# A change to a kernel

A Trainium2 kernel in Tile. Each change is traced through the code before it is run; then its result is given, and at the end why.

## The inputs

From the reference program:

~~~python
D_MODEL = 1024
BATCH = 1
SEQ = 256
DEPTH = 2
D_MIX = D_MODEL
D_RG = D_MIX // 2
RG_BLOCKS = 8
RG_BLOCK_W = D_RG // RG_BLOCKS
CONV_W = 4
RG_C = 8.0
GLA_HEADS = 4
GLA_VD = D_MIX - D_RG
GLA_KD = GLA_VD // 2
GLA_DK = GLA_KD // GLA_HEADS
GLA_DV = GLA_VD // GLA_HEADS
GLA_RANK = 16
GLA_TAU = 16.0
GLA_CHUNK = 64
D_IN = 2 * D_RG + 2 * GLA_KD + 2 * GLA_VD + GLA_RANK
D_FF = 2816
N_EXPERTS = 8
TOP_K = 2
N_DENSE = (DEPTH + 1) // 2
N_MOE = DEPTH // 2
EPS = 1e-6
DEPTH_2 = 1
GRID_W = 64
CTX_LEN = 256
HEAD_DIM = 64
A_HEADS = 4
R_HEADS = 4
R_DK = 64
R_DV = 128
A_QK = A_HEADS * 2 * HEAD_DIM
A_V = A_HEADS * 2 * HEAD_DIM
R_QK = R_HEADS * R_DK
R_V = R_HEADS * R_DV
D_IN_2 = 2 * A_QK + A_V + 2 * R_QK + 2 * R_V
D_MIX_2 = A_V + R_V
Q_BLOCK = 128
RET_CHUNK = 128
ROPE_BASE = 10000.0
N_EXPERTS_2 = 64
N_GROUPS = 8
TOPK_GROUPS = 4
TOP_K_2 = 8
D_EXPERT = D_MODEL // 4
D_SHARED = D_MODEL // 4
ROUTED_SCALE = 2.5
MOE_BLOCK = 128
NORM_EPS = 1e-6
_drawn_inputs = setup_inputs
def setup_inputs(seed=0):
    out = dict(first_inputs(seed))
    for name, value in second_inputs(seed + 1).items():
        if name != "x":
            out[name + "_2"] = value
    return out
def setup_inputs(seed=0):
    import zlib
    import numpy as np
    out = dict(_drawn_inputs(seed))
    spreads = {}
    factors = {'rg_ba': 31.975,
     'rg_bx': 6.36,
     'lambda_q2_2': 3.128,
     'lambda_k2_2': 8.0,
     'dattn_norm_g_2': 3.303,
     'ret_norm_g_2': 3.69}
    for name, (base, spread) in spreads.items():
        noise = np.random.default_rng([zlib.crc32(name.encode()), seed]).standard_normal(out[name].shape)
        drawn = base * np.exp(spread * noise) if base else spread * noise
        out[name] = __import__('jax').numpy.asarray(drawn.astype(out[name].dtype))
    for name, factor in factors.items():
        out[name] = (out[name] * factor).astype(out[name].dtype)
    return out
~~~

## The kernel

This version passes the check below. Parts that the changes do not touch are left out, as marked.

~~~python
import numpy as np
from contextlib import ExitStack
import concourse.bass as bass
import concourse.tile as tile
from concourse import mybir
F32 = mybir.dt.float32
F32R = mybir.dt.float32r
I32 = mybir.dt.int32
U32 = mybir.dt.uint32
AF = mybir.ActivationFunctionType
OP = mybir.AluOpType
AX = mybir.AxisListType
PSUM = bass.MemoryType.PSUM
# ... lines 14 to 45 left out
def _ccols():
    o = 0
    for name, n in (("id", 128), ("tri", 128), ("ones", 128), ("iota", 128), ("causal", 64), ("lt8", 64),
# ... lines 49 to 53 left out
def _consts():
# ... lines 55 to 60 left out
    put("ones", np.ones((128, 128)))
    put("tri", (p[:, None] < p[None, :]).astype(np.float32))
    put("iota", np.broadcast_to(p[None], (128, 128)))
    put("causal", ((p[:, None] % 64) <= p[None, :64]).astype(np.float32))
    lt = (np.arange(8)[None, :] < np.arange(8)[:, None]).astype(np.float32)
    put("lt8", np.broadcast_to(lt.reshape(1, 64), (128, 64)))
# ... lines 67 to 73 left out
    put("cap", np.broadcast_to(cap[None], (128, 64)))
    return c
def _consts2():
    p = np.arange(128, dtype=np.float32)
    rel = p[None, :] - p[:, None]
    one = np.ones((128, 1), np.float32)
# ... lines 80 to 82 left out
def _rope():
    f32 = np.float32
    t = np.arange(256)
    rows = (t // 64).astype(f32)
    cols = (t % 64).astype(f32)
    inv = np.power(f32(10000.0), -np.arange(16, dtype=f32) / f32(16)).astype(f32)
    ang = np.stack([rows[:, None] * inv, cols[:, None] * inv], 1).astype(f32)
# ... lines 90 to 109 left out
def layout(I):
    I = {k: np.asarray(v) for k, v in I.items()}
# ... lines 112 to 152 left out
    A["fg"] = np.stack([np.broadcast_to(I["final_g"], (128, 1024)),
                        np.broadcast_to(I["final_norm_g_2"], (128, 1024))])
# ... lines 155 to 175 left out
    put("ret", np.concatenate([np.broadcast_to(v[None], (64, 4)) for v in (rf, rb)]))
    put("dg", I["dattn_norm_g_2"].reshape(128, 1))
    put("rg", I["ret_norm_g_2"].reshape(128, 1))
    put("rbias", np.broadcast_to(I["router_bias_2"].reshape(1, 64), (128, 64)))
    put("retb", np.broadcast_to(np.concatenate([rf, rb])[None], (128, 8)))
    A["lq"] = np.broadcast_to(np.concatenate([I[n + "_2"].reshape(64) for n in
# ... lines 182 to 195 left out
        self.k, self.order, self.at = k, [], 0
# ... lines 197 to 259 left out
class K:
    def __init__(self, ctx, tc, I, out, dbg=None, stop=None):
        self.ctx, self.tc, self.nc, self.I, self.out = ctx, tc, tc.nc, I, out
        self.dbg, self.stop = dbg or {}, stop
        nc = tc.nc
        self.V, self.S, self.G, self.T = nc.vector, nc.scalar, nc.gpsimd, nc.tensor
# ... lines 266 to 281 left out
    def split(self, w, eng=None):
        hi = self.sb.tile([128, 1024], F32R, name="whi", tag="whi", bufs=NSPLIT)
        lo = self.sb.tile([128, 1024], F32R, name="wlo", tag="wlo", bufs=NSPLIT)
        self.S.copy(hi, w)
# ... lines 286 to 289 left out
    def mm3(self, out, x, w, start, stop):
        mm = self.T.matmul
        mm(out, x[0], w[0], start=start, stop=False, skip_group_check=True)
        mm(out, x[0], w[1], start=False, stop=False, skip_group_check=True)
        mm(out, x[1], w[0], start=False, stop=stop, skip_group_check=True)
    def fill(self, n=1, other=1):
        while self.fillers and (n > 0 and self.ring.can_get() if self.fillers[0][0] else other > 0):
            weights, f = self.fillers.pop(0)
            f()
            n -= weights
            other -= not weights
    def setup(self, pp):
        nc, sb, V, S = self.nc, self.sb, self.V, self.S
        I = self.I
        self.par = sb.tile([128, NPAR], F32, name="par")
        nc.scalar.dma_start(self.par, I["par"])
        lq = pp.tile([128, 4, 64], F32, name="lq")
        nc.scalar.dma_start(lq, I["lq"].rearrange("p (a b) -> p a b", a=4))
        self.x = sb.tile([128, 2, 1024], F32, name="x")
        nc.scalar.dma_start(self.x, I["x"].rearrange("(t p) d -> p t d", p=128))
        self.cst = sb.tile([128, NCST], F32, name="cst")
        nc.scalar.dma_start(self.cst, I["cst"])
        self.mhalf = sb.tile([128, 8], F32, name="mhalf")
        V.memset(self.mhalf, -0.5)
        self.cT = []
        for k, src in enumerate((("c",), ("c2", "cc"))):
            t = sb.tile([128, 8, 32], F32, name="cT%d" % k)
            a = sb.tile([128, 8 * len(src)], F32, name="cs%d" % k)
            for j, n in enumerate(src):
                S.activation(out=a[:, 8 * j:8 * j + 8], in_=self.p(n), func=AF.Silu)
                w = 32 // len(src)
                V.tensor_copy(t[:, :, j * w:(j + 1) * w],
                              a[:, 8 * j:8 * j + 8].unsqueeze(2).broadcast_to([128, 8, w]))
            self.cT.append(t)
        self.ident = self.c("id")
        self.ones = self.c("ones")
        n = 20
        lo = PAR["lam"][0]
        v = self.par[:, lo:lo + n]
        t = [pp.tile([128, n], F32, name="sp%d" % i) for i in range(7)]
        nv, al, e, s, s2, a, m = t
        V.tensor_scalar(out=nv, in0=v, scalar1=-1.0, scalar2=None, op0=OP.mult)
        V.tensor_tensor(out=al, in0=v, in1=nv, op=OP.max)
        S.activation(out=e, in_=al, func=AF.Exp, scale=-1.0)
        V.tensor_scalar(out=a, in0=e, scalar1=2.0, scalar2=None, op0=OP.add)
        V.reciprocal(out=s, in_=a)
        V.tensor_tensor(out=s, in0=s, in1=e, op=OP.mult)
        V.tensor_tensor(out=s2, in0=s, in1=s, op=OP.mult)
        V.tensor_scalar(out=a, in0=s2, scalar1=1.0 / 17, scalar2=1.0 / 15, op0=OP.mult, op1=OP.add)
        for k in (13, 11, 9, 7, 5, 3, 1):
            V.tensor_tensor(out=a, in0=a, in1=s2, op=OP.mult)
            V.tensor_scalar(out=a, in0=a, scalar1=1.0 / k, scalar2=None, op0=OP.add)
        V.tensor_tensor(out=a, in0=a, in1=s, op=OP.mult)
        V.tensor_scalar(out=m, in0=nv, scalar1=0.0, scalar2=None, op0=OP.max)
        self.sp = sb.tile([128, n], F32, name="sp")
        V.scalar_tensor_tensor(out=self.sp, in0=a, scalar=2.0, in1=m, op0=OP.mult, op1=OP.add)
        self.sp2 = sb.tile([128, 8], F32, name="sp2")
        V.tensor_scalar(out=self.sp2, in0=self.sp[:, :8], scalar1=2.0, scalar2=None, op0=OP.mult)
        self.nsp4 = sb.tile([128, 8], F32, name="nsp4")
        V.tensor_scalar(out=self.nsp4, in0=self.sp[:, :8], scalar1=-4.0, scalar2=None, op0=OP.mult)
        self.lg = sb.tile([128, 12], F32, name="lg")
        V.tensor_scalar(out=self.lg, in0=self.sp[:, 8:20], scalar1=-1.0, scalar2=None, op0=OP.mult)
        self.rbh = sb.tile([128, 16], F32, name="rbh")
        lo = PAR["rb0"][0]
        V.tensor_scalar(out=self.rbh, in0=self.par[:, lo:lo + 16], scalar1=0.5, scalar2=None, op0=OP.mult)
        self.gnh = sb.tile([128, 4], F32, name="gnh")
        lo = PAR["gn0"][0]
        V.tensor_scalar(out=self.gnh[:, 0:2], in0=self.par[:, lo:lo + 2], scalar1=0.5, scalar2=None, op0=OP.mult)
        V.tensor_scalar(out=self.gnh[:, 2:3], in0=self.p("dg"), scalar1=0.8, scalar2=None, op0=OP.mult)
        V.tensor_scalar(out=self.gnh[:, 3:4], in0=self.p("rg"), scalar1=0.5, scalar2=None, op0=OP.mult)
        pr = pp.tile([128, 2, 64], F32, name="lpr")
        V.tensor_tensor(out=pr, in0=lq[:, 0:2], in1=lq[:, 2:4], op=OP.mult)
        l2 = pp.tile([128, 2], F32, name="l2")
        V.reduce_sum(out=l2, in_=pr, axis=AX.X)
        S.activation(out=l2, in_=l2, func=AF.Exp)
        self.nlam = sb.tile([128, 1], F32, name="nlam")
        V.tensor_tensor(out=self.nlam, in0=l2[:, 1:2], in1=l2[:, 0:1], op=OP.subtract)
        lam_init = 0.8 - 0.6 * float(np.exp(-0.3 * 0))
        V.tensor_scalar(out=self.nlam, in0=self.nlam, scalar1=-lam_init, scalar2=None, op0=OP.add)
    def ada_piece(self, st, b, i, al):
        T, sb, l = self.T, self.sb, st["l"]
        k0, n = ADA[b]
        if b == 0 and i == 0:
            st["bada"] = sb.tile([12, 512], F32, name="bada", tag="bada", bufs=1)
            self.nc.scalar.dma_start(st["bada"], self.I["bada"][l])
            st["mod"] = sb.tile([128, 32], F32, name="mod%d" % l, tag="mod", bufs=2)
        if i == 0:
# ... lines 377 to 392 stand in the diff
        pt = al([128, 4, 128])
        for j in range(4):
            T.transpose(pt[:, j, :], rows[:, 128 * j:128 * j + 128], self.ident)
        v = pt.rearrange("p j (g r) -> p g j r", r=32)
        m = st["mod"][:, 8 * b:8 * b + 16]
        nm = ((("mix0", "mix1", "g1"), ("ffn0", "ffn1", "g2"))[b // 2])[l]
        V.tensor_copy(m.rearrange("p (g j) -> p g j", g=4), v[:, :, :, 0])
        mods = [("12"[b // 2], m)]
        if b == 0 and l == 2:
            mc = sb.tile([128, 16], F32, name="modc")
            V.tensor_copy(mc.rearrange("p (g j) -> p g j", g=4), v[:, :, :, 16])
            mods.append(("c", mc))
        for k, m in mods:
            A = st["A" + k] = sb.tile([128, 8], F32, name="A" + k, tag="A" + k, bufs=1 if k == "c" else 2)
            V.scalar_tensor_tensor(out=A, in0=m[:, 8:16], scalar=1.0, in1=self.p(nm), op0=OP.add, op1=OP.mult)
            st["B" + k] = m[:, 0:8]
    def ada_gate(self, st, b, al, j):
        nm = "gm" if b == 1 else "gf"
# ... lines 411 to 417 stand in the diff
            return pool.tile(shape, F32, name="ada", tag=tag, bufs=bufs)
        def al2(shape):
            ps, tag, bufs = self.spare
            return ps.tile(shape, F32, name="ada", tag=tag, bufs=bufs)
        jobs, rest = [], []
        for st, b in todo:
            for i in range(2 * ADA[b][1]):
                jobs.append((True, lambda st=st, b=b, i=i: self.ada_piece(st, b, i, al)))
                if rest and i % 2 == 0:
                    jobs.append(rest.pop(0))
            while rest:
                jobs.append(rest.pop(0))
            if b % 2 == 0:
                rest = [(False, lambda st=st, b=b: self.ada_cols(st, b, al2))]
            else:
                rest = [(False, lambda st=st, b=b, j=j: self.ada_gate(st, b, al2, j)) for j in range(2)]
        return jobs + rest
    def rms(self, v, n):
        r = self.sb.tile([128, 8], F32, name="rstd", tag="rstd", bufs=2)
        self.G.tensor_tensor(out=r[:, :n], in0=v, in1=self.mhalf[:, :n], op=OP.pow)
        return r
    def msq(self):
        return self.sb.tile([128, 8], F32, name="msq", tag="msq", bufs=4)
    def norm(self, x, xn, ss=None, junk=None, raws=0):
        V, S = self.V, self.S
        v = self.msq()
        if ss is None:
            ss = self.msq()
            sq = [xn[:, 0], xn[:, 1]] if junk is None else junk
            S.activation(out=sq[0], in_=x[:, 0], func=AF.Square, scale=1.0 / 32, accum_out=ss[:, 0:1])
            V.scalar_tensor_tensor(out=sq[1], in0=x[:, 1], scalar=1.0 / 1024, in1=x[:, 1], op0=OP.mult, op1=OP.mult, accum_out=ss[:, 1:2])
            V.tensor_scalar(out=v[:, 0:2], in0=ss[:, 0:2], scalar1=EPS, scalar2=None, op0=OP.add)
        else:
            V.scalar_tensor_tensor(out=v[:, 0:2], in0=ss[:, 0:4:2], scalar=EPS, in1=ss[:, 1:4:2], op0=OP.add, op1=OP.add)
        r = self.rms(v[:, 0:2], 2)
        self.ring.early(1, raws, self.G)
        self.scaled(x, xn, r)
    def scaled(self, x, xn, r):
        V, S = self.V, self.S
        S.activation(out=xn[:, 0, 0:512], in_=x[:, 0, 0:512], func=AF.Copy, scale=r[:, 0:1])
        V.tensor_scalar(out=xn[:, 1], in0=x[:, 1], scalar1=r[:, 1:2], scalar2=None, op0=OP.mult)
        S.activation(out=xn[:, 0, 512:1024], in_=x[:, 0, 512:1024], func=AF.Copy, scale=r[:, 0:1])
    def act_tiles(self):
        hi = self.sb.tile([128, 8, 256], F32R, name="acth", tag="acth", bufs=2)
        lo = self.sb.tile([128, 8, 256], F32R, name="actl", tag="actl", bufs=2)
        return hi, lo
    def put(self, ps, A, B, hi, lo, on_act):
        V, S = self.V, self.S
        n = ps.shape[-1]
        t = self.sb.tile([128, 2, 256], F32, name="putt", tag="putt", bufs=3)[:, 0, :n]
        if on_act:
            S.activation(out=t, in_=ps, func=AF.Identity, bias=B, scale=A)
            S.copy(hi, t)
        else:
            S.activation(out=hi, in_=ps, func=AF.Identity, bias=B, scale=A)
            V.tensor_scalar(out=t, in0=ps, scalar1=A, scalar2=B, op0=OP.mult, op1=OP.add)
        return lambda: V.tensor_tensor(out=lo, in0=t, in1=hi.bitcast(F32), op=OP.subtract)
    def flip_xn(self, xn, ps, tags, dp):
        tag, bufs = tags[dp]
        b = ps.tile([128, 2, 256], F32, name="tps", tag=tag, bufs=bufs)
        for t in range(2):
            for k in range(2):
                d = 2 * dp + k
                self.T.transpose(b[:, k, 128 * t:128 * t + 128], xn[:, t, 128 * d:128 * d + 128], self.ident)
        return b
    def to_T(self, xn, A, B, ps, tags, banks=None):
        hi, lo = self.act_tiles()
        V, S = self.V, self.S
        if banks is None:
            banks = [self.flip_xn(xn, ps, tags, dp) for dp in range(4)]
        tt = {}
        def scaled(dp):
            b = banks[dp]
            t = tt[dp] = self.sb.tile([128, 2, 256], F32, name="putt", tag="putt", bufs=3)
            for k in range(2):
                d = 2 * dp + k
                if dp % 2 == 0:
                    S.activation(out=t[:, k], in_=b[:, k], func=AF.Identity, bias=B[:, d:d + 1], scale=A[:, d:d + 1])
                else:
                    V.tensor_scalar(out=t[:, k], in0=b[:, k], scalar1=A[:, d:d + 1], scalar2=B[:, d:d + 1], op0=OP.mult, op1=OP.add)
        def parts(dp):
            c = slice(2 * dp, 2 * dp + 2)
            S.copy(hi[:, c], tt[dp])
# ... lines 501 to 512 left out
    def proj_T(self, h, ps, w2s=None, after=()):
        for g in range(2):
            wh, wl = w2s[g] if w2s is not None else self.granule()
            for ct in range(2):
                for k in range(4):
# ... lines 518 to 521 left out
                    for i, (a, b) in enumerate(((wh, 0), (wh, 1), (wl, 0))):
                        mm(out, a[:, o:o + 128], h[b][:, d, :], start=(g == 0 and ct == 0 and k == 0 and i == 0),
                           stop=(g == 1 and k == 3 and i == 2), skip_group_check=True)
# ... lines 525 to 535 left out
    def proj_tok256(self, h, ps, w2s, after=()):
        for g in range(2):
            wh, wl = w2s[g]
            for k in range(4):
                d = 4 * g + k
                for t in range(2):
# ... lines 542 to 544 left out
                    for i, (a, b) in enumerate(((0, wh), (0, wl), (1, wh))):
                        mm(ps[:, t, :], x[a], b[:, o:o + 256], start=(d == 0 and t == 0 and i == 0),
                           stop=(d == 7 and i == 2), skip_group_check=True)
# ... lines 548 to 583 left out
    def mixer(self, l, st, h, jobs):
        nc, V, S, T, sb, I = self.nc, self.V, self.S, self.T, self.sb, self.I
        flat = "p a b -> p (a b)"
        with self.pool("mx") as mp, self.pool("mxp", PSUM) as ps:
# ... lines 588 to 601 left out
            for j in range(2):
                b = bank([128, 2, 256], "y")
                self.proj_T(h, b)
                S.copy(up[:, 2 * j:2 * j + 2, 3:259], b)
# ... lines 606 to 608 left out
            S.copy(fh, wfl)
            V.tensor_tensor(out=fl, in0=wfl, in1=fh.bitcast(F32), op=OP.subtract)
            b = bank([128, 512], "t")
            for d in range(8):
                for i, (a, k) in enumerate(((fh, 0), (fh, 1), (fl, 0))):
                    T.matmul(b[:16, :256], a[:, 16 * d:16 * d + 16], h[k][:, d, :], start=(d == 0 and i == 0),
                             stop=(d == 7 and i == 2), skip_group_check=True)
            fT = mp.tile([16, 256], F32, name="fT")
            S.copy(fT, b[:16, :256])
# ... lines 618 to 664 left out
            S.copy(k, bk)
# ... lines 666 to 671 left out
            V.tensor_tensor(out=d1, in0=cs, in1=cs[:, :, 31:32].broadcast_to([128, 8, 64]), op=OP.subtract)
# ... lines 673 to 680 left out
            V.tensor_tensor(out=d2, in0=cs, in1=cs[:, :, 63:64].broadcast_to([128, 8, 64]), op=OP.subtract)
# ... lines 682 to 695 left out
            for t in range(2):
                S.copy(v[:, t], pv[t])
            self.fill(2)
            sps = [bank([128, 2, 2, 64], "y") for _ in range(2)]
            for n in range(4):
                r, t = (n % 2) * 64, n // 2
                for hd in range(4):
                    hb = (hd % 2) * 64
                    T.matmul(sps[hd % 2][r:r + 64, t, hd // 2, :], kl[hb:hb + 64, 4 * (hd // 2) + n, :],
                             q[hb:hb + 64, hd // 2, 64 * n:64 * n + 64], start=True, stop=True, skip_group_check=True)
            kps = bank([128, 2, 256], "t")
            for t in range(2):
                for ct in range(2):
                    T.transpose(kps[:, t, 128 * ct:128 * ct + 128], k[:, ct, 128 * t:128 * t + 128], self.ident)
# ... lines 710 to 719 left out
            for par in range(2):
                for r in (0, 64):
                    V.copy_predicated(out=sT[r:r + 64, :, par, r:r + 64],
                                      mask=mask[r:r + 64].unsqueeze(1).broadcast_to([64, 4, 64]),
                                      data=sps[par][r:r + 64].rearrange("p a b c -> p (a b) c"))
            ket = mp.tile([128, 2, 256], F32, name="ket", tag="zA")
            S.copy(ket, kps)
# ... lines 727 to 742 left out
            for n in range(3):
                r, t = (n % 2) * 64, n // 2
                for hd in range(4):
                    hb = (hd % 2) * 64
                    T.matmul(ups[n % 2][hb:hb + 64, n // 2, hd // 2, :], ket[r:r + 64, t, 64 * hd:64 * hd + 64],
                             v[r:r + 64, t, 128 * hd:128 * hd + 128], start=True, stop=True, skip_group_check=True)
# ... lines 749 to 752 left out
            S.copy(stt[:, 0], ups[0][:, 0])
# ... lines 754 to 760 left out
            for j in range(2):
                c = slice(2 * j, 2 * j + 2)
                V.tensor_tensor(out=hs[:, c], in0=hs[:, c], in1=gl[:, c], op=OP.mult)
                S.copy(cat[0][:, c], hs[:, c])
# ... lines 765 to 774 left out
            for t in range(2):
                for hd in range(4):
                    T.matmul(po[t][:, 128 * hd:128 * hd + 128], sT[:, 2 * t + hd // 2, hd % 2, :], v[:, t, 128 * hd:128 * hd + 128],
                             start=True, stop=False, skip_group_check=True)
                    for n in (2 * t, 2 * t + 1):
                        if n:
                            r = (n % 2) * 64
                            T.matmul(po[t][r:r + 64, 128 * hd:128 * hd + 128], qin[:, hd // 2, hd % 2, 64 * n:64 * n + 64],
                                     stt[:, n - 1, hd // 2, :], start=False, stop=n % 2 == 1, skip_group_check=True)
# ... lines 784 to 802 left out
    def head_norm(self, sq, po, sg, mult=True):
# ... lines 804 to 812 left out
        for t in range(2):
            src = sg[:, t] if mult else po[t]
            V.tensor_tensor(out=sg[:, t].rearrange("p (a b) -> p a b", a=4), in0=src.rearrange("p (a b) -> p a b", a=4),
                            in1=r[:, 4 * t:4 * t + 4].unsqueeze(2).broadcast_to([128, 4, 128]), op=OP.mult)
    def heads_T(self, ps, src, gain, cat, tags):
        V, S, T = self.V, self.S, self.T
        for j in range(2):
            b = ps.tile([128, 2, 256], F32, name="hT", tag=tags[j][0], bufs=tags[j][1])
            for i in range(2):
                for t in range(2):
                    c = 2 * j + i
                    T.transpose(b[:, i, 128 * t:128 * t + 128], src[:, t, 128 * c:128 * c + 128], self.ident)
# ... lines 825 to 829 left out
    def ffn(self, h, nu, ps, finish, pool, nfill, tbufs, mid={}):
        V, S, T = self.V, self.S, self.T
        y = [[ps.tile([128, 512], F32, name="fy", tag="y", bufs=4) for _ in range(2)] for _ in range(2)]
        pend = None
        def second(u, G):
            b = ps.tile([128, 2, 2, 128], F32, name="gT", tag="t", bufs=tbufs)
            for f in range(2):
                for t in range(2):
                    T.transpose(b[:, f, t], G[t][:, 128 * f:128 * f + 128], self.ident)
# ... lines 839 to 841 left out
            S.copy(gh, bf)
# ... lines 843 to 891 left out
    def gather_jobs(self, mp, ps, blocks, moe):
        V, S, T = self.V, self.S, self.T
# ... lines 894 to 908 left out
        def turned():
# ... lines 910 to 912 left out
            for j in range(nb):
                for t in range(2):
                    T.transpose(b[:, j, t], Pf[:, t, 128 * j:128 * j + 128], self.ident)
            PT = mp.tile([128, 2, 2, 128], F32R, name="PT", tag="PT", bufs=3)
            S.copy(PT[:, :nb], b[:, :nb])
            gp = ps.tile([128, 2], F32, name="gp", tag="t", bufs=2)
            for j, blk in enumerate(blocks):
                o = 0
                for col, n in blk:
                    for t in range(2):
                        T.matmul(gp[o:o + n, j:j + 1], Pf[:, t, 128 * j + o:128 * j + o + n], gate[:, t, col:col + 1],
                                 start=t == 0, stop=t == 1, skip_group_check=True)
                    o += n
            gs = mp.tile([128, 2], F32, name="gs", tag="gs", bufs=2)
            S.copy(gs[:, :nb], gp[:, :nb])
# ... lines 928 to 942 left out
        def part(d):
# ... lines 944 to 946 left out
            for t in range(2):
                for xx in (xnh, xnl):
                    T.matmul(b, xx[:, t, 128 * d:128 * d + 128], R["P"][:, t, :n], start=i == 0, stop=i == 3,
                             skip_group_check=True)
# ... lines 951 to 964 left out
    def experts(self, groups, nu, moe, gp, mp, ps, R, extra, tail, lead=()):
        V, S, T = self.V, self.S, self.T
# ... lines 967 to 974 left out
        def second(st):
            G, u, y = st["G"], st["u"], st["y"]
            def flip():
                b = ps.tile([128, 2, 128], F32, name="gT", tag="t", bufs=2)
                for f in range(2):
                    T.transpose(b[:, f], G[:, 128 * f:128 * f + 128], self.ident)
                if st["light"]:
                    st["g"] = mp.tile([128, 2, 128], F32, name="ghf", tag="gh", bufs=2)
                    S.copy(st["g"], b)
                else:
                    gh = mp.tile([128, 2, 128], F32R, name="gh", tag="gh", bufs=2)
                    gl = mp.tile([128, 2, 128], F32R, name="glo", tag="glo", bufs=2)
                    S.copy(gh, b)
                    V.tensor_tensor(out=gl, in0=b, in1=gh.bitcast(F32), op=OP.subtract)
                    st["g"] = (gh, gl)
            def go():
                if st["light"]:
                    w2 = [self.ring.get(), self.ring.get()]
                    g = st["g"]
                    for f in range(2):
                        for cc in range(2):
                            for e in range(2):
                                mm(y[cc][64 * e:64 * e + 64, :], g[:, f, 64 * e:64 * e + 64],
                                   w2[e][:, 1024 * f + 512 * cc:1024 * f + 512 * cc + 512], start=f == 0, stop=f == 1,
                                   skip_group_check=True)
# ... lines 1000 to 1008 left out
        def scatter(st, last=False):
# ... lines 1010 to 1013 left out
            for cc in range(2):
# ... lines 1015 to 1017 left out
                S.copy(yh[:, c], yg[cc])
# ... lines 1019 to 1021 left out
            def job(cc, t):
                c = slice(512 * cc, 512 * cc + 512)
                b = ps.tile([128, 512], F32, name="sc", tag="ty"[t] if last else "t", bufs=(2, 4)[t] if last else 2)
                mm(b, PT[:, j, t], yh[:, c], start=True, stop=False, skip_group_check=True)
                mm(b, PT[:, j, t], yl[:, c], start=False, stop=True, skip_group_check=True)
# ... lines 1027 to 1029 left out
        for gi, blocks in enumerate(groups):
# ... lines 1031 to 1039 left out
            for j, blk in enumerate(blocks):
# ... lines 1041 to 1043 left out
                for u in range(nu):
# ... lines 1045 to 1049 left out
                    for half in range(2):
                        if light:
                            w = [self.ring.get(), self.ring.get()]
                        for k in range(4):
                            d = 4 * half + k
                            if light:
                                for e in range(2):
                                    mm(hb[64 * e:64 * e + 64, :], x[:, d, 64 * e:64 * e + 64],
                                       w[e][:, 512 * k:512 * k + 512], start=d == 0, stop=d == 7, skip_group_check=True)
# ... lines 1059 to 1101 left out
    def dense_fallback(self, n, src, gtab, moe, ps):
        tc, nc, V, S, T = self.tc, self.nc, self.V, self.S, self.T
        xnh, xnl, A, B, gf = [moe[k] for k in ("xnh", "xnl", "A", "B", "gf")]
        mm = T.matmul
        with self.pool("fb") as fp:
            h = self.sb.tile([128, 8, 256], F32, name="hfb", tag="actl", bufs=2)
            for dp in range(4):
                b = ps.tile([128, 2, 256], F32, name="fbt", tag="t", bufs=2)
                for k in range(2):
                    d = 2 * dp + k
                    for t in range(2):
                        o = b[:, k, 128 * t:128 * t + 128]
                        mm(o, xnh[:, t, 128 * d:128 * d + 128].bitcast(F32), self.ident, start=True, stop=False, skip_group_check=True)
                        mm(o, xnl[:, t, 128 * d:128 * d + 128].bitcast(F32), self.ident, start=False, stop=True, skip_group_check=True)
# ... lines 1116 to 1122 left out
            with tc.For_i(0, n) as i:
# ... lines 1124 to 1139 left out
                for t in range(2):
                    b = ps.tile([128, 2, 128], F32, name="fbg", tag="t", bufs=2)
                    for f in range(2):
                        T.transpose(b[:, f], G[:, t, 128 * f:128 * f + 128], self.ident)
                    S.copy(gT, b)
# ... lines 1145 to 1149 left out
    def xn_parts(self, xn, xnh, xnl, t, eng=None):
        self.S.copy(xnh[:, t], xn[:, t])
# ... lines 1152 to 1155 left out
    def router_parts(self, rp, n):
        S, V, w = self.S, self.V, self.rw
        wh = rp.tile([128, 8 * n], F32R, name="rwh")
        wl = rp.tile([128, 8 * n], F32R, name="rwl")
        S.copy(wh, w)
        V.tensor_tensor(out=wl, in0=w, in1=wh.bitcast(F32), op=OP.subtract)
        return wh, wl
    def router(self, rp, ps, wh, wl, n, h):
        S, V, T = self.S, self.V, self.T
        b = ps.tile([128, 512], F32, name="lgT", tag="t", bufs=2)
        for d in range(8):
            for i, (a, k) in enumerate(((wh, 0), (wh, 1), (wl, 0))):
                T.matmul(b[:n, :256], a[:, n * d:n * d + n], h[k][:, d, :], start=(d == 0 and i == 0), stop=(d == 7 and i == 2),
                         skip_group_check=True)
        lT = rp.tile([n, 256], F32, name="lT")
        S.copy(lT, b[:n, :256])
        b2 = ps.tile([128, 2, n], F32, name="lgp", tag="t", bufs=2)
        for t in range(2):
            T.transpose(b2[:, t], lT[:, 128 * t:128 * t + 128], self.ident[:n, :n])
        return b2
    def rank8(self, rp, v):
        V = self.V
        s = [128, 2, 8, 8]
        o, e = v.unsqueeze(2).broadcast_to(s), v.unsqueeze(3).broadcast_to(s)
# ... lines 1180 to 1190 left out
    def moe1(self, st, st2, ss, hcf):
        nc, tc, V, S, T, I = self.nc, self.tc, self.V, self.S, self.T, self.I
        A, B = st["A2"], st["B2"]
        with self.pool("me") as mp, self.pool("mep", PSUM) as ps, self.pool("eg") as gp:
# ... lines 1195 to 1203 left out
            with self.pool("rt") as rp:
# ... lines 1205 to 1211 left out
                S.copy(lg, lgp)
# ... lines 1213 to 1224 left out
                tri, ones = self.c("tri"), self.ones
                T.matmul(b[:, 0], tri, sel[:, 0], start=True, stop=True, skip_group_check=True)
                T.matmul(b[:, 1], ones, sel[:, 0], start=True, stop=False, skip_group_check=True)
                T.matmul(b[:, 1], tri, sel[:, 1], start=False, stop=True, skip_group_check=True)
# ... lines 1229 to 1237 left out
                on = rp.tile([128, 1], F32, name="on")
# ... lines 1239 to 1243 left out
                V.tensor_tensor(out=gate, in0=gate, in1=s.unsqueeze(2).broadcast_to([128, 2, 8]), op=OP.mult)
                for i, f in enumerate(jobs):
                    f()
                    if i == 2:
                        fb = ps.tile([128, 512], F32, name="flp", tag="t", bufs=2)
                        T.matmul(fb[0:1, 0:1], on, ones[:, 0:1], start=True, stop=True)
# ... lines 1250 to 1262 left out
            with tc.If(fl > 0):
                with self.pool("fg") as fp:
                    gtab = fp.tile([128, 2, N1 * NU], F32, name="gtab")
                    V.tensor_tensor(out=ov, in0=ov, in1=gate, op=OP.mult)
                    for t in range(2):
                        V.tensor_copy(gtab[:, t].rearrange("p (a b) -> p a b", b=NU),
                                      ov[:, t].unsqueeze(2).broadcast_to([128, N1, NU]))
                    self.dense_fallback(N1 * NU, I["wm"], gtab, moe, ps)
            with self.pool("ex") as ep:
# ... lines 1272 to 1274 left out
                def parts(k):
# ... lines 1276 to 1278 left out
                    S.copy(out["hc"][0][:, c], hcf[:, c])
# ... lines 1280 to 1290 left out
    def mixer2(self, st, jobs, hc, sx, su):
        nc, V, S, T, sb, I = self.nc, self.V, self.S, self.T, self.sb, self.I
        mm = T.matmul
        with self.pool("m2") as mp, self.pool("m2p", PSUM) as ps:
# ... lines 1295 to 1315 left out
            for j in range(2):
                b = bank([128, 2, 256], "h")
                self.proj_T(hc, b, wk[j], [lambda: self.fill(1)] * 2)
                S.copy(dkT[:, 2 * j:2 * j + 2, 0:256], b)
# ... lines 1320 to 1350 left out
            def flip(ro, dst, scale=1.0):
                b = bank([128, 2, 256], "t")
                for ct in range(2):
                    for t in range(2):
                        T.transpose(b[:, ct, 128 * t:128 * t + 128], ro[:, t, 128 * ct:128 * ct + 128], self.ident)
                S.activation(out=dst, in_=b, func=AF.Copy, scale=scale)
            def value(vt, i, j, hh, w2s, f1, f2):
                b = proj(hh, w2s, f1, f2)
                S.copy(vt[:, i, :, 256 * j:256 * j + 256], b)
# ... lines 1360 to 1379 left out
            for k in range(2):
                V.tensor_tensor(out=ex[:, 4 * k:4 * k + 4], in0=ex[:, 4 * k:4 * k + 4],
                                in1=c2[:, 2 + k:3 + k].broadcast_to([128, 4, 128]), op=OP.mult)
# ... lines 1383 to 1404 left out
            def att_b(u):
                p = st8[u]
                b = bank([128, 4, 128], "t")
                for k in range(4):
                    T.transpose(b[:, k], p[:, 0, 128 * k:128 * k + 128], self.ident)
                aT = st8[u] = mp.tile([128, 4, 128], F32, name="aT", tag="aT")
                S.copy(aT, b)
            def att_c(u):
                hd, t = units[u]
                for k in range(4):
                    mm(oa[t][:, 128 * hd:128 * hd + 128], st8[u][:, k], dv[:, k // 2, k % 2, 128 * hd:128 * hd + 128],
                       start=k == 0, stop=k == 3, skip_group_check=True)
# ... lines 1417 to 1434 left out
            def kv(srcs, tiles):
                k = mp.tile([128, 2, 256], F32, name="kdec", tag="kdec")
                for i, t in enumerate(tiles):
                    V.tensor_tensor(out=k[:, i].rearrange("p (a b) -> p a b", a=4), in0=srcs[:, t].rearrange("p (a b) -> p a b", a=4),
                                    in1=kd[:, 4 * i:4 * i + 4].unsqueeze(2).broadcast_to([128, 4, 64]), op=OP.mult)
                return k
            def kvm(k, i0, tiles):
                b = bank([128, 4, 128], "t")
                for i, t in enumerate(tiles):
                    for hd in range(4):
                        mm(b[64 * i:64 * i + 64, hd], k[:, i, 64 * hd:64 * hd + 64], rv[:, i0, t, 128 * hd:128 * hd + 128],
                           start=True, stop=True, skip_group_check=True)
# ... lines 1447 to 1458 left out
            S.copy(scx, kvm(ka, 0, (0, 1)))
# ... lines 1460 to 1467 left out
            def state_b():
# ... lines 1469 to 1471 left out
                S.copy(S0[0:64], scx[0:64])
                S.copy(S1[64:128], scx[64:128])
                for hd in range(4):
                    V.tensor_scalar(out=ga[:, hd], in0=scx[:, hd], scalar1=gc[:, hd:hd + 1], scalar2=None, op0=OP.mult)
            def keys_T():
                for j in range(2):
                    b = bank([128, 2, 256], "t")
                    for i in range(2):
                        for t in range(2):
                            T.transpose(b[:64, i, 128 * t:128 * t + 128], ro4[:, t, 64 * (2 * j + i):64 * (2 * j + i) + 64], self.ident)
                    S.copy(rkT[:, 2 * j:2 * j + 2], b[:64])
# ... lines 1483 to 1493 left out
            def queries_T(j):
                for hd in (2 * j, 2 * j + 1):
                    b = bank([128, 256], "t")
                    for t in range(2):
                        T.transpose(b[:, 128 * t:128 * t + 128], rq2[:, t, hd].rearrange("p a b -> p (a b)"), self.ident)
                    S.copy(rqT[:, hd], b)
# ... lines 1500 to 1508 left out
            def scores(t):
                s = bank([128, 4, 128], "t")
                for hd in range(4):
                    mm(s[:, hd], rkT[:, hd, 128 * t:128 * t + 128], rqT[0:64, hd, 128 * t:128 * t + 128],
                       start=True, stop=True, skip_group_check=True)
                sT[t] = mp.tile([128, 4, 128], F32, name="rsT", tag=("t1", "aT")[t])
                V.tensor_tensor(out=sT[t], in0=s, in1=Dm, op=OP.mult)
            def queries():
                queries_T(1)
                V.tensor_tensor(out=qdec, in0=rqT.rearrange("p h (t k) -> p h t k", t=2),
                                in1=qd.unsqueeze(2).broadcast_to([128, 4, 2, 128]), op=OP.mult)
# ... lines 1520 to 1522 left out
            def out(t):
                for hd in range(4):
                    o = po[t][:, 128 * hd:128 * hd + 128]
                    mm(o, sT[t][:, hd], rv[:, 1, t, 128 * hd:128 * hd + 128], start=True, stop=False, skip_group_check=True)
                    mm(o, qdec[:, hd, t, :], Sx[t][:, hd, :], start=False, stop=True, skip_group_check=True)
# ... lines 1528 to 1541 left out
    def moe2(self, st, ss):
        nc, tc, V, S, T, I, sb = self.nc, self.tc, self.V, self.S, self.T, self.I, self.sb
        A, B = st["A2"], st["B2"]
        with self.pool("me") as mp, self.pool("mep", PSUM) as ps, self.pool("eg") as gp:
# ... lines 1546 to 1552 left out
            ident = self.ident
            with self.pool("sh") as sp, self.pool("rt") as rp:
# ... lines 1555 to 1570 left out
                V.tensor_tensor(out=sel, in0=sc, in1=self.p("rbias").unsqueeze(1).broadcast_to(s3), op=OP.add)
# ... lines 1572 to 1585 left out
                def b16(a):
                    return a.rearrange("p t g -> p (t g)").unsqueeze(2).broadcast_to(s16)
# ... lines 1588 to 1592 left out
                thr = m8[:, :, 7:8].broadcast_to(s3)
# ... lines 1594 to 1601 left out
                for t in range(2):
                    V.tensor_tensor_scan(out=cum[:, t], data0=self.ones[:, :64], data1=eq[:, t], initial=0.0, op0=OP.mult, op1=OP.add)
# ... lines 1604 to 1619 left out
                def slots():
                    b = ps.tile([128, 512], F32, name="cntp", tag="t", bufs=2)
                    for t in range(2):
                        T.matmul(b[:64, 0:1], mk[:, t], self.ones[:, 0:1], start=t == 0, stop=t == 1, skip_group_check=True)
# ... lines 1624 to 1626 left out
                    V.tensor_scalar(out=dg, in0=ident[:64, :64], scalar1=key, scalar2=None, op0=OP.mult)
                    b = ps.tile([128, 512], F32, name="posT", tag="t", bufs=2)
                    T.matmul(b[:64, 0:256], mk[:, 0], tri2, start=True, stop=False, skip_group_check=True)
                    T.matmul(b[:64, 128:256], mk[:, 1], tri2[:, 0:128], start=False, stop=True, skip_group_check=True)
                    S.copy(posT, b[:64, 0:256])
                def ranks():
                    b = ps.tile([128, 512], F32, name="keyr", tag="t", bufs=2)
                    T.matmul(b[:64, 0:64], self.ones[:64, :64], dg, start=True, stop=True)
# ... lines 1635 to 1643 left out
                for t in range(2):
                    T.transpose(b[:64, 128 * t:128 * t + 128], sc[:, t], ident)
                S.copy(gT, b[:64, 0:256])
                b = ps.tile([128, 512], F32, name="ordp", tag="t", bufs=2)
                T.matmul(b[0:1, 0:64], pm[:, 0:1], perm, start=True, stop=True, skip_group_check=True)
                T.matmul(b[0:1, 64:128], cnt, perm, start=True, stop=True, skip_group_check=True)
# ... lines 1650 to 1656 left out
                for i, a in enumerate((posT, gT)):
                    for t in range(2):
                        T.matmul(b[:, i, t], a[:, 128 * t:128 * t + 128], perm, start=True, stop=True, skip_group_check=True)
# ... lines 1660 to 1679 left out
            with tc.If(fl > 0):
                with self.pool("fg") as fp:
                    gtab = fp.tile([128, 2, N2], F32, name="gtab")
                    V.tensor_tensor(out=gtab, in0=pos, in1=self.c("cap").unsqueeze(1).broadcast_to([128, 2, 64]), op=OP.is_ge)
                    V.tensor_tensor(out=gtab, in0=gtab, in1=gate, op=OP.mult)
                    b = ps.tile([128, 512], F32, name="fb1", tag="t", bufs=2)
                    T.transpose(b[:64, 0:64], perm, ident[:64, :64])
                    for t in range(2):
                        T.transpose(b[:64, 128 + 128 * t:256 + 128 * t], gtab[:, t], ident)
                    pT = fp.tile([64, 384], F32, name="pT")
                    S.copy(pT[:, 0:64], b[:64, 0:64])
                    S.copy(pT[:, 128:384], b[:64, 128:384])
                    b = ps.tile([128, 2, 64], F32, name="fb2", tag="t", bufs=2)
                    for t in range(2):
                        T.matmul(b[:, t], pT[:, 128 + 128 * t:256 + 128 * t], pT[:, 0:64], start=True, stop=True, skip_group_check=True)
# ... lines 1695 to 1733 left out
        I, nc = self.I, self.nc
# ... lines 1735 to 1756 left out
        I = self.I
# ... lines 1758 to 1848 left out
    arrays, I = {}, {}
# ... lines 1850 to 1852 left out
        I[name] = nc.dram_tensor(f"in_{name}_dram", a.shape, mybir.dt.from_np(a.dtype), kind="ExternalInput").ap()
# ... lines 1854 to 1859 left out
~~~

## The check

Each version is built for the chip and then run in the instruction-level simulator with its race detector on. The run must end, and the outputs must be finite and agree with the reference within bounds. A version can fail by a data race, a semaphore race, a deadlock, NaN or inf, wrong values, a read of memory that it has not written, or a refusal by the build. The simulator fills memory that was never written with NaN and refuses most reads of bytes that still belong to an earlier tile. Tile gives a tile its slot at its first write; tiles of one tag take their slots in the order in which the code first writes them, while other ready work may be reordered; a deadlock over slots is found when the kernel is built.

## Change 1, to the kernel above

~~~diff
--- before.py
+++ after.py
@@ -377,16 +377,15 @@
             st["acc"] = al([128, 512])
         w = self.ring.get()
         for j in range(4):
-            g, d = j % n, 4 // n * i + j // n
-            T.matmul(st["acc"][32 * g:32 * g + 32, :], self.cT[l // 2][:, d, :], w[:, 512 * j:512 * j + 512],
-                     start=d == 0, stop=False, skip_group_check=True)
+            T.matmul(st["acc"][32 * j:32 * j + 32, :], self.cT[l // 2][:, 4 // n * i + j // n, :], w[:, 512 * j:512 * j + 512],
+                     start=i == 0, stop=i == 2 * n - 1 and j >= n, skip_group_check=True)
         if i == 2 * n - 1:
             for g in range(n):
                 o = CST["sel"][0] + 32 * (k0 + g)
                 T.matmul(st["acc"][32 * g:32 * g + 32, :], self.cst[0:12, o:o + 32],
                          st["bada"], start=False, stop=True, skip_group_check=True)
             rows = st["rows", b] = sb.tile([128, 512], F32, name="adrow", tag="adrow", bufs=1)
-            self.S.copy(rows[:32 * n], st["acc"][:32 * n])
+            self.S.copy(rows, st["acc"])
     def ada_cols(self, st, b, al):
         T, V, sb, l = self.T, self.V, self.sb, st["l"]
         rows = st["rows", b]
@@ -411,7 +410,9 @@
         if j == 0:
             st[nm] = self.sb.tile([128, 1024], F32, name=nm, tag=nm, bufs=1)
         pb = al([128, 512])
-        self.T.matmul(pb, self.ones[32 * j:32 * j + 1, :], st["rows", b][32 * j:32 * j + 1, :], start=True, stop=True)
+        for k in range(2):
+            o = 32 * (j + 2 * k)
+            self.T.matmul(pb, self.ident[:, o:o + 1].broadcast_to([128, 128]), st["rows", b], start=k == 0, stop=k == 1)
         self.S.copy(st[nm][:, 512 * j:512 * j + 512], pb)
     def ada_jobs(self, todo, pool, tag="a", bufs=1):
         def al(shape):
~~~

### Trace

1. The diff, hunk by hunk.
- Hunk 1a, `ada_piece` weight matmuls: the output quadrant of `st["acc"]` becomes `32 * j` instead of `32 * (j % n)`; `start` becomes `i == 0`; `stop` becomes `i == 2 * n - 1 and j >= n`. The `cT` index keeps its formula.
- Hunk 1b: the copy into `rows` (tag "adrow") covers all 128 partitions instead of `32 * n`.
- Hunk 2, `ada_gate`: one K=1 matmul with `ones` becomes two K=128 matmuls into `pb`, with the stationary operand `self.ident[:, o:o + 1].broadcast_to([128, 128])` and the whole of `rows` as moving operand.

2. The value of n. `ADA` is left out. `ada_cols` copies 16 columns with `g=4` from `v[:, :, :, 0]`, so even b uses four 32-partition groups: n = 4. `ada_gate` runs `for j in range(2)` and fills `st[nm][:, 512 * j:...]`, so odd b has n = 2. Check against the contraction: n = 4 gives i = 0..7 and d = i; n = 2 gives i = 0..3 and d = 2i + j // 2, which is 0..7. Both agree with `cT` of shape [128, 8, 32].

3. Even b, n = 4. Old g = j % 4 = j and old d = i, so `d == 0` equals `i == 0`. The condition `j >= 4` never holds, so `stop` stays False. `rows[:128]` is all of `rows`. The instructions come out identical, and `ada_cols` sees the same data.

4. Odd b, n = 2, by hand. Trip i = 0: j = 0..3 write quadrants 0, 1, 2, 3 with d = 0, 0, 1, 1, all `start=True`. Does one start wipe another group? The Trainium skill, page "PSUM — Partial Sum Buffer", states that a first matmul clears the bits of the bank only on the quadrants it writes, and that groups in different quadrants of one bank are independent. Each output is 32 partitions at 0, 32, 64, 96 with 512 fp32 columns, one quadrant each. Trip i = 1: d = 2, 2, 3, 3, accumulating. Trip i = 3: d = 6, 6, 7, 7, `stop` on j = 2, 3. The bias matmuls then close quadrants 0 and 1 with `stop=True`. Every group has one start and one stop.

5. Content. Weight slab j belongs to column group j % 2 and chunk d, as before. Quadrant g holds the even-d sum plus the bias for group g; quadrant g + 2 holds the odd-d sum for group g. The full value is quadrant g plus quadrant g + 2, with the bias counted once.

6. The copy `self.S.copy(rows, st["acc"])`. Is any of it unwritten? All four quadrants, 512 columns, were written at i = 0. `acc` is `al([128, 512])` and `rows` is [128, 512], so shapes match and no allocation grows. All these matmuls use K = 128 from partition 0 in different column tiles, which the same page allows within one bank.

7. `ada_gate` values. j = 0: o = 0, 64. j = 1: o = 32, 96. The stationary operand has element [k, m] = ident[k, o], so the output is pb[m, :] = rows[o, :] on all 128 partitions. The sum is rows[32j] + rows[32j + 64], which is step 5's total. Row 32j is the row the old line read, and row 32j + 64 uses the same column 0 of `cT`. The `put` of "id" is left out; the printed transposes use it as the identity. The other 127 rows are multiplied by zero, which is harmless only if they are finite; step 6 shows all were written from `cT`, whose 32 columns `setup` fills. Only the order of fp32 addition changes.

8. Legality of the new operand. It is fp32 in SBUF, dim 0 steps one row, start partition 0 equals that of `rows`, and the free dim has step 0 with count 128. The Trainium skill, page "TensorE: Matmul & The Clock Gate", gives a column step range of -1,023 to 1,024 for fast weight load, which contains 0, and excludes fp32 from that mode anyway. On whether the builder takes step 0 for a stationary operand, the Trainium skill does not say. No printed matmul has such an operand, so this question stays open. Offsets o ≤ 96 lie inside the 128 columns of `ident`, written by the DMA into `self.cst` in `setup`.

9. Group flags in `pb`. k = 0 starts, k = 1 stops, both on the same [128, 512] region of a fresh tile, with nothing between them in program order. The call has no `skip_group_check`, and the group is a plain well-formed pair. In `acc` all calls carry `skip_group_check=True`.

10. Ordering. No tile, tag or `bufs` changes, and `ring.get()` is still called once per piece. The gate matmuls read `rows` after the ScalarE copy, a tracked tile dependency; the next "adrow" tile is written after both gate jobs, since `while rest` drains them within the next block's jobs as before. No wait is removed.

11. Weighing. Values, accumulation flags, written memory and slots all close on printed lines. The riskiest new data access is the full read of `st["acc"]` and `rows` for n = 2, closed by `start=i == 0` on `st["acc"][32 * j:32 * j + 32, :]` for j = 0..3. The one open item is a possible refusal of the step-0 stationary operand, which no printed line or rule establishes. The version is expected to pass.

Verdict before the run: it passes the check (chance of passing: 80 in 100).

### Result

The version passed the check.

## Why change 1 passed

A near version failed with a data race:

~~~text
PsumBankConflict: PSUM bank conflict (core 0): PE WRITE(ada_576) and the earlier PE WRITE(ada_576) both use PSUM bank 5, partitions 0-31, and nothing orders them: the earlier instruction is PE instruction #249 and engine PE is only synchronized with PE instructions through #244. PSUM collision: two Tensor Engine matmuls from different row tiles (stationary operands at SBUF partitions 0 and 64, tiling mode 32x128) write the same PSUM bank quadrant (partitions 0-127 and 0-127) without ordering. The PE array runs different row tiles of one tiling mode concurrently; on trn2 this is NRT error 1004 (PSUM_COLLISION) at 4 or more fp32 columns per matmul and silently wrong sums at 1-2 columns.
[cut]
~~~

From that version to this one:

~~~diff
--- before.py
+++ after.py
@@ -413,5 +413,5 @@
         for k in range(2):
             o = 32 * (j + 2 * k)
-            self.T.matmul(pb, self.ones[o:o + 1, :], st["rows", b][o:o + 1, :], start=k == 0, stop=k == 1)
+            self.T.matmul(pb, self.ident[:, o:o + 1].broadcast_to([128, 128]), st["rows", b], start=k == 0, stop=k == 1)
         self.S.copy(st[nm][:, 512 * j:512 * j + 512], pb)
     def ada_jobs(self, todo, pool, tag="a", bufs=1):
~~~

The change most easily breaks in `ada_gate`. With n = 2 the sum is split over quadrants j and j + 2 of `rows`, so two matmuls must add rows `o = 32 * (j + 2 * k)` into one tile `pb`: 0 and 64 for j = 0, 32 and 96 for j = 1.

The near version took `self.ones[o:o + 1, :]` and `st["rows", b][o:o + 1, :]`. The Trainium skill, page "TensorE: Matmul & The Clock Gate", takes the row tile from the operands' start partition, so these two matmuls sit in different row tiles. The message names "stationary operands at SBUF partitions 0 and 64", both writing partitions 0-127 of bank 5, which matches j = 0. The deciding rule is in the message and in the page "PSUM — Partial Sum Buffer": writes from different row tiles of one tiling mode into one bank and quadrant collide unless software orders them.

This version uses `self.ident[:, o:o + 1].broadcast_to([128, 128])` with all of `st["rows", b]`. Both matmuls have K = 128 from partition 0, one row tile; `o` selects a column of `ident`, not a partition. The original kernel was safe with one matmul per `pb`. A step-0 stationary operand on the chip: not run.

The trace in hindsight. Step 10 gives a false reason for a true conclusion: `while rest` runs only after the next block's last piece, which is the piece that writes the next "adrow" tile. The two gate jobs come earlier because `if rest and i % 2 == 0` pops them at i = 0 and i = 2, before i = 2 * n - 1. Step 6's "K = 128" holds for the weight matmuls only; the unchanged bias matmuls take `self.cst[0:12, o:o + 32]`, K = 12 from partition 0. Steps 6 and 7 decided the values: all four quadrants are written at i = 0, and pb is rows[32j] + rows[32j + 64]. Step 8 noted "start partition 0 equals that of `rows`", the fact that prevents the collision, but no step asked whether the two `pb` matmuls share a row tile; step 9 relied on "program order". The result settles step 8's doubt for the build and simulator: step 0 is accepted. Step 2 inferred n with `ADA` left out; step 5 assumed the slab layout; step 7 assumed the left-out "id"; step 10 did not cover the last `rest`, returned by `jobs + rest`.

To carry over. When one matmul becomes two that accumulate into the same PSUM bank and quadrant, compare the start partitions of their operands: short-K slices at different 32-partition starts are different row tiles, and if both are of one tiling mode, queue order does not keep them apart. Full-K operands from partition 0 keep both in one row tile.
